# A change to a kernel

A Trainium2 kernel in raw Bass. Each change is traced through the code before it is run; then its result is given, and at the end why.

## The inputs

From the reference program:

~~~python
D_MODEL = 1024
BATCH = 1
SEQ = 256
DEPTH = 1
ATTN_HEADS = 8
ATTN_KV_HEADS = 2
ATTN_GROUP = ATTN_HEADS // ATTN_KV_HEADS
ATTN_HEAD_DIM = 64
ATTN_WIDTH = ATTN_HEADS * ATTN_HEAD_DIM
KV_WIDTH = ATTN_KV_HEADS * ATTN_HEAD_DIM
WINDOW = 128
ATTN_BLOCK = 128
HGRN_HEADS = 4
HGRN_DK = 128
HGRN_DV = 128
HGRN_WIDTH = HGRN_HEADS * HGRN_DK
HGRN_V_WIDTH = HGRN_HEADS * HGRN_DV
HGRN_CHUNK = 32
N_BRANCHES = 2
IN_WIDTH = ATTN_WIDTH + 2 * KV_WIDTH + 2 * HGRN_WIDTH + 2 * HGRN_V_WIDTH + N_BRANCHES * D_MODEL
PEER_HEADS = 8
PEER_N_KEYS = 128
PEER_N_EXPERTS = PEER_N_KEYS * PEER_N_KEYS
PEER_KEY_DIM = 128
PEER_TOPK = 16
PEER_TOKEN_BLOCK = 128
EPS = 1e-6
MASK_VALUE = -1e30
N_MEM = 256
D_MIX = D_MODEL
D_A = D_MIX // 4
D_B = D_MIX // 4
D_C = D_MIX // 2
H_A = 4
H_B = 4
H_C = 4
DH_A = D_A // H_A
DH_B = D_B // H_B
DH_C = D_C // H_C
CHUNK = 128
CONV_B = 31
CONV_C = 4
CONV_F = 3
N_XHEADS = 4
DH_X = D_MODEL // N_XHEADS
D_FF = ((8 * D_MODEL // 3 + 255) // 256) * 256
def setup_inputs(seed=0):
    out = dict(first_inputs(seed))
    for name, value in second_inputs(seed + 1).items():
        if name != "x":
            out[name + "_2"] = value
    return out
def setup_inputs(seed=0):
    import zlib
    import numpy as np
    out = dict(_drawn_inputs(seed))
    spreads = {}
    factors = {'hgrn_lb_logits': 3.351,
     'norm_mix_g_2': 2.989,
     'b_igate_2': 64.0,
     'ln_a_g_2': 8.0,
     'ln_a_b_2': 8.0,
     'conv_b_b_2': 4.061,
     'gn_b_g_2': 8.0,
     'gn_b_b_2': 8.0,
     'conv_c_b_2': 3.574,
     'hn_c_g_2': 7.824,
     'skip_c_2': 8.0,
     'norm_x_g_2': 8.0,
     'norm_mem_g_2': 8.0,
     'norm_ffn_g_2': 11.962,
     'conv_f_b_2': 17.227,
     'final_g_2': 7.844}
    for name, (base, spread) in spreads.items():
        noise = np.random.default_rng([zlib.crc32(name.encode()), seed]).standard_normal(out[name].shape)
        drawn = base * np.exp(spread * noise) if base else spread * noise
        out[name] = __import__('jax').numpy.asarray(drawn.astype(out[name].dtype))
    for name, factor in factors.items():
        out[name] = (out[name] * factor).astype(out[name].dtype)
    return out
~~~

## The kernel

This version passes the check below. Parts that the changes do not touch are left out, as marked.

~~~python
from contextlib import ExitStack
import numpy as np
import concourse.bass as bass
from concourse import mybir
ALU = mybir.AluOpType
ACT = mybir.ActivationFunctionType
F32 = mybir.dt.float32
F32R = mybir.dt.float32r
BF16 = mybir.dt.bfloat16
F16 = mybir.dt.float16
U32 = mybir.dt.uint32
I32 = mybir.dt.int32
AX = mybir.AxisListType.X
P = 128
D = 1024
T = 256
TB = 2
KD = D // P
# ... lines 19 to 23 left out
NRAW = 4
NSPL = 3
# ... lines 26 to 31 stand in the diff
    ("w_in_g", 16),
    ("w_ap", 4),
# ... lines 34 to 49 left out
    ("w_down", 22),
]
# ... lines 52 to 58 stand in the diff
CON2 = [
    ("mean64", 128), ("mean128", 128), ("ones", 128), ("causal", 128), ("sel", 512), ("lng", 256), ("lnb", 256),
# ... lines 61 to 63 left out
def offsets(table):
# ... lines 65 to 69 left out
KOFF, NKEEP = offsets(KEEP)
# ... lines 71 to 74 left out
BASE, NU = {}, 0
for _name, _k in STREAMS:
    BASE[_name] = NU
    NU += _k
def pair_table():
# ... lines 80 to 86 left out
    last, freed, first, n = [], [], {}, {"ev_act": 0, "ev_dve": 0}
    for name, a, b, size, by in stages:
        first[name] = len(last)
# ... lines 90 to 93 left out
    return last, freed, first
# ... lines 95 to 101 stand in the diff
    return BASE["w2_t"] + 6 <= slot < BASE["w2_t"] + 14
# ... lines 103 to 118 left out
U1_STEPS = (1,) * 13 + (2,)
SEMS = """
hi lo_dve lo_pool w acc0 acc1 acc2 ev_act ev_dve
n_sq n_sum n_rstd n_scaled n_scaled0 n_tr n_hi n_lo r_add r_part final half
sig lb_dve lb_act at_bias at_pe at_act at_dve hi_ev hg_pe hg_act hg_dve mg_sum mg_hi mg_lo
sc_pe sc_act rt_pe rt_act rt_dve g_og g_pe g_mul ca_hi ca_lo
wsT wg_hi wg_lo gr_pe gr_act gr_dve ma_pe ma_act ma_dve ma_pool mb_pe mb_act mb_dve mc_pe mc_act mc_dve
# ... lines 126 to 131 stand in the diff
        self.sem, self.n = sem, 0
    def __call__(self, ins):
        self.n += 1
        return ins.then_inc(self.sem, 1)
class Side:
# ... lines 137 to 150 left out
            self.step()
# ... lines 152 to 158 stand in the diff
            return c.enter_context(nc.sbuf_tensor(name, [P, n], dt))
        def sem(name):
            return ctx.enter_context(nc.semaphore(name))
        banks = [ctx.enter_context(nc.psum_tensor(f"bank{i}", [P, 512], F32)) for i in range(8)]
# ... lines 163 to 166 left out
        xres = sb("xres", 2048)
        hTh = sb("hTh", 2048, F32R)
        hTl = sb("hTl", 2048, F32R)
        small = sb("small", 256)
# ... lines 171 to 182 left out
        first_cut = (sb("first_h", 2 * T, F32R), sb("first_l", 2 * T, F32R))
# ... lines 184 to 186 left out
        with ExitStack() as c:
            A2 = sb("A2", 32768, c=c)
        with ExitStack() as c:
            R3 = (sb("R3h", 4096, F32R, c), sb("R3l", 4096, F32R, c))
            A3 = sb("A3", 24576, c=c)
        A4 = sb("A4", 8192)
# ... lines 193 to 198 stand in the diff
        def pick(tile, at, table):
            def f(name, a=0, b=None):
                o, n = table[name]
                return tile[:, at + o + a:at + o + (n if b is None else b)]
            return f
        def t3(ap, a):
            return ap.rearrange("p (a b) -> p a b", a=a)
# ... lines 206 to 213 left out
        def a2(at, n):
            return A2[:, at:at + n]
        at0 = NCON2 + D + 1536
# ... lines 217 to 219 left out
        K_ = pick(keep, 0, KOFF)
        ident = K_("ident")
        hTv = (t3(hTh[:, :], KD), t3(hTl[:, :], KD))
# ... lines 223 to 276 left out
        keys = a2(26112, 2048)
        val = a2(30208, 256)
        idx = a2(30464, 256)
        idxf = a2(30720, 256)
        best = a2(30976, 128)
        posu = a2(31104, 384)
# ... lines 283 to 289 stand in the diff
            return t3((hTh, hTl)[part][:, :], 8)[:, n % 8, :]
        memx = a3(0, 2048)
        mscr = a3(2048, 2048)
        yT = two(sub(R3, 0, 2048), 8)
        mT = two(sub(R3, 2048, 4096), 8)
        assert 8192 + at0 + 2048 <= 256 * 61 and 8192 + at0 + 4096 <= 256 * 72
        C2 = pick(A3, 0, OFF2)
        gfin = A3[:, NCON2:NCON2 + D]
        wc = A3[:, NCON2 + D:NCON2 + D + 1536].rearrange("p (q h e) -> p q h e", q=3, h=4)
        kT2 = t3(memx, 8)
# ... lines 300 to 350 left out
        def pe_program(e):
# ... lines 352 to 358 left out
            def mm(o, l, r, st=True, sp_=True):
                return e.matmul(o, l, r, start=st, stop=sp_, skip_group_check=True)
            def three(o, a, b, start, stop):
                mm(o, a[0], b[0], start, False)
                mm(o, a[0], b[1], False, False)
                return mm(o, a[1], b[0], False, stop)
# ... lines 365 to 443 left out
            def norm_head(j, src, u0, spins):
# ... lines 445 to 451 left out
                bk = 4 + pair[0] % 3
                use(bk)
                spin(spins[2], 7)
                for i in range(2):
                    wv = two(unit(u0 + i), KD)
                    for k in range(KD):
# ... lines 458 to 461 left out
                        ins = three(banks[bk][:, 256 * i:256 * i + 256], [z[:, k, :] for z in wv],
                                    [z[:, k, :] for z in hTv], k == 0, k == KD - 1)
# ... lines 464 to 467 left out
                free[bk] = (s[by], n_ev)
# ... lines 469 to 475 stand in the diff
                    wv = [z.rearrange("p (n k c) -> p n k c", n=per, k=K) for z in unit(i)]
                    for j in range(per):
                        n = u * per + j
                        q = pair[0]
                        bk = 4 + q % 3
                        if n % 2 == 0:
                            use(bk)
# ... lines 483 to 490 stand in the diff
                            by, n_ev = PAIR_FREED[q]
                            free[bk] = (s[by], n_ev)
                            pair[0] += 1
                    ins.then_inc(s["w"], 1)
                    if after:
                        after(u)
                    side.step(steps[(i + 1) % len(steps)])
            def lin_A(u0, src, K, N, bks, ready, pair=True, split=None):
# ... lines 499 to 508 left out
                units = K // per
                for u in range(units - 2 if pair else units):
                    ready(u * per)
                    wv = [t3(z, per) for z in unit(u0 + u)]
                    block(u, 0, wv)
                    mid.step()
                    block(u, 1, wv).then_inc(s["w"], 1)
# ... lines 516 to 523 left out
                block(units - 1, 0, wb).then_inc(s["acc0"], 1)
                if nh == 2:
                    block(units - 2, 1, wa, 0)
                    block(units - 1, 1, wb, 0).then_inc(s["acc1"], 1)
                    if split is not None:
                        for c in range(2):
                            if c:
                                e.wait_ge(s["r_add"], 4 * split + 1)
# ... lines 532 to 543 left out
                    else:
                        block(units - 2, 1, wa, 1).then_inc(s["w"], 1)
                        block(units - 1, 1, wb, 1).then_inc(s["w"], 1)
                else:
                    block(units - 2, 1, wa).then_inc(s["w"], 1)
                    block(units - 1, 1, wb).then_inc(s["w"], 1)
                side.step()
            def attention(blk):
# ... lines 552 to 554 left out
                for h2 in range(4):
                    use(h2)
                    pb = t3(banks[h2][:, :], 2)
# ... lines 558 to 597 left out
            def hgrn_inner(z):
                e.wait_ge(s["hg_dve"], 12)
                bk = (7, 3)[z]
# ... lines 601 to 634 left out
            def hgrn():
# ... lines 636 to 660 left out
                for z in range(2):
                    e.wait_ge(s["hg_act"], 8 + z)
                    use(1 + z)
                    mm(banks[1 + z][:, :], C1("mean128"), h_sq[:, z * 512:(z + 1) * 512]).then_inc(s["hg_pe"], 1)
                    free[1 + z] = (s["hg_dve"], 22 + z)
                yield
            def routing(b):
                for _ in range(29):
                    yield
                e.wait_ge(s["rt_dve"], 4 * b + 2)
                use(b)
                for q, z in enumerate([sel_i[0], sel_i[1], bex]):
                    ins = tr(banks[b][:, q * P:(q + 1) * P], z)
                ins.then_inc(s["rt_pe"], 1)
                free[b] = (s["rt_dve"], 4 * b + 3)
                yield
# ... lines 677 to 684 stand in the diff
                    use(bk)
                    for q in range(OB):
                        for j in range(2):
                            ins = mm(banks[bk][:, q * 64:(q + 1) * 64], o1[:, q // 2, :, q % 2], o2[:, q // 2, j, :, q % 2],
# ... lines 689 to 842 left out
            def cross_scores(h2, b):
                e.wait_ge(s["ev_act"], PAIR_FREED[PAIR["w_xq"] + 2 * h2 + 1][1])
                use(b)
                pb = t3(banks[b][:, :], 2)
# ... lines 847 to 892 left out
            wv = [t3(z, KD) for z in unit(i)]
# ... lines 894 to 896 left out
            wv = [t3(z, KD) for z in unit(i + 1)]
# ... lines 898 to 916 left out
            lin_A(BASE["w_out"], mrg, KD, D, (0, 1, 2, 3), lambda k: e.wait_ge(s["mg_lo"], k // 2 + 1),
# ... lines 918 to 921 left out
            for b in range(TB):
                for g in range(4):
                    e.wait_ge(s["ev_act"], PAIR_FREED[PAIR["w_pq"] + 2 * g + 1][1])
                    use(g)
                    for q in range(4):
                        ins = mm(banks[g][:, q * P:(q + 1) * P], qT[:, 4 * g + q, b * P:(b + 1) * P],
                                 keys[:, (4 * g + q) * P:(4 * g + q + 1) * P])
# ... lines 929 to 938 stand in the diff
                if n == 62:
# ... lines 940 to 942 left out
                both = [n] if n < 126 else [126, 127]
# ... lines 944 to 949 stand in the diff
                                 [z[:, h * 512:(h + 1) * 512] for z in w], m == 0, m == 127)
# ... lines 951 to 957 left out
                else:
                    ins.then_inc(s["acc0"], 1)
                    down(1, 126, 0)
                    down(1, 127, 0).then_inc(s["acc1"], 1)
                    down(1, 126, 1).then_inc(s["w"], 1)
                    down(1, 127, 1).then_inc(s["w"], 1)
                side.step()
                if n == 72:
                    side.lists[0].append(mem_norm())
            for i in range(4):
                free[i] = (s["r_add"], 4 + i + 1)
            side.lists[0].append(bridge())
# ... lines 970 to 981 left out
            for i in range(2):
                wv = [t3(z, 4) for z in unit(BASE["w2_v"] + i)]
# ... lines 984 to 1024 left out
            lin_A(BASE["w_down"], aF, 22, D, (0, 1, 2, 3), lambda k: e.wait_ge(s["ff_lo"], k + 1), split=4)
        def act_program(e):
# ... lines 1027 to 1029 left out
            def act(o, i, func, **kw):
                return e.activation(o, i, func, **kw)
# ... lines 1032 to 1038 left out
            def squares(src, scratch, b, h):
                o = b * D + h * 512
                act(scratch[:, o:o + 512], src[:, o:o + 512], ACT.Square, scale=float(D ** -0.5),
                    accum_out=small[:, 4 * b + h:4 * b + h + 1]).then_inc(s["n_sq"], 1)
# ... lines 1043 to 1047 left out
            def part_squares(r, scratch):
                for b, h, n in ((0, 0, 512), (0, 1, 512), (1, 0, 512), (1, 1, 256)):
# ... lines 1050 to 1054 left out
                    act(scratch[:, o:o + n], xres[:, o:o + n], ACT.Square, scale=float(D ** -0.5),
                        accum_out=small[:, 4 * b + h:4 * b + h + 1]).then_inc(s["n_sq"], 1)
# ... lines 1057 to 1073 left out
            def lin_T(u0, units, evict, after=None, per=1, steps=(1,)):
                for u in range(units):
                    i = u0 + u
                    hi(i + 2)
                    if (u + 1) * per % 2 == 0:
                        q = pair[0]
                        e.wait_ge(s["w"], i + 1)
                        evict((u + 1) * per - 2, t3(banks[4 + q % 3][:, :], 2))
                        pair[0] += 1
                    if after:
                        after(u)
                    side.step(steps[(i + 1) % len(steps)])
# ... lines 1086 to 1124 left out
            def hgrn():
# ... lines 1126 to 1141 left out
                for b in range(TB):
                    e.wait_ge(s["hg_pe"], b + 3)
                    act(kdT[:, b], t3(banks[b][:, :], 4), ACT.Copy).then_inc(s["hg_act"], 1)
# ... lines 1145 to 1156 left out
                e.wait_ge(own.sem, own.n)
# ... lines 1158 to 1161 left out
                act(yhT[0].rearrange("p a b -> p (a b)"), yo, ACT.Copy).then_inc(s["hg_act"], 1)
                yield
            def late_gates():
# ... lines 1165 to 1170 left out
                for n in range(8):
# ... lines 1172 to 1175 left out
                    e.wait_ge(s["ev_act"], PAIR_FREED[PAIR["w_in_g"] + n][1])
                    act(z, z, ACT.Sigmoid).then_inc(s["sig"], 1)
                    yield
            def routing(b):
                for _ in range(21):
                    yield
                e.wait_ge(s["rt_dve"], 4 * b + 1)
                act(bex, bex, ACT.Exp).then_inc(s["rt_act"], 1)
                yield
                for _ in range(8):
                    yield
# ... lines 1187 to 1196 stand in the diff
                for b in range(TB):
                    for h in range(2):
                        squares(memx, mscr, b, h)
                        yield
# ... lines 1201 to 1218 left out
            def gate_rows():
# ... lines 1220 to 1223 left out
                e.wait_ge(own.sem, own.n)
# ... lines 1225 to 1233 left out
            def mixer_a():
# ... lines 1235 to 1237 left out
                act(yT[0][:, 0:2, :], t3(vg, 2), ACT.Copy).then_inc(s["ma_act"], 1)
                side.marks.add("y_a")
                yield
            def mixer_b():
# ... lines 1242 to 1252 left out
                e.wait_ge(own.sem, own.n)
# ... lines 1254 to 1349 left out
            def copy_to(dst, n0=0):
                return lambda n, pb: act(dst[:, n0 + n:n0 + n + 2, :], pb, ACT.Copy).then_inc(s["ev_act"], 1)
# ... lines 1352 to 1356 left out
            act(W(0)[0][:, 0:512], raw[0][:, 0:512], ACT.Copy).then_inc(s["hi_half"], 1)
            e.wait_ge(s_raw[0], 16)
            act(W(0)[0][:, 512:UNIT], raw[0][:, 512:UNIT], ACT.Copy).then_inc(s["hi"], 1)
# ... lines 1360 to 1362 left out
            act(W(1)[0][:, 0:512], raw[1][:, 0:512], ACT.Copy).then_inc(s["hi_half"], 1)
            norm_hi_tiles(0, "g_mix", range(3, 6))
            act(W(1)[0][:, 512:UNIT], raw[1][:, 512:UNIT], ACT.Copy).then_inc(s["hi"], 1)
# ... lines 1366 to 1373 left out
            act(av, banks[6][:, 256:512], ACT.Copy).then_inc(s["ev_act"], 1)
            pair[0] += 1
            def take_in(n, pb):
                dst, func = [(q_s, ACT.Silu), (f_s, ACT.Sigmoid), (hg_s, ACT.Copy)][n // 4]
                act(t3(dst, 4)[:, n % 4:n % 4 + 2, :], pb, func).then_inc(s["ev_act"], 1)
# ... lines 1379 to 1383 left out
            for b in range(TB):
                e.wait_ge(s["w"], BASE["w_in_hi"] + 4)
                act(hi_s[:, b * 512:(b + 1) * 512], banks[5 + b][:, :], ACT.Copy).then_inc(s["hi_ev"], 1)
            def take_gate(n, pb):
                act(ga[:, n:n + 2, :] if n < 8 else gh[:, n - 8:n - 6, :], pb, ACT.Copy).then_inc(s["ev_act"], 1)
# ... lines 1389 to 1393 left out
            def merge_hi(n, pb=None):
                if n:
                    e.wait_ge(s["mg_sum"], n // 2)
                    act(mrg[0][:, n - 2:n, :], ga[:, n - 2:n, :], ACT.Copy).then_inc(s["mg_hi"], 1)
# ... lines 1398 to 1407 left out
            for b in range(TB):
                for g in range(4):
                    e.wait_ge(s["sc_pe"], 4 * b + g + 1)
# ... lines 1411 to 1419 stand in the diff
            side.drain()
            def first_cuts(u):
                if u == 64:
# ... lines 1423 to 1428 stand in the diff
                    side.drain()
                cut_acts(n + 2)
                if n == 126:
                    continue
                side.step()
                if n == 72:
                    side.lists[0].append(mem_norm())
            side.lists[0].append(bridge())
            hi(BASE["w_xk"] + 2)
            side.step()
# ... lines 1439 to 1447 left out
            act(wgp[0][:, :], C2("wgate"), ACT.Copy).then_inc(s["wg_hi"], 1)
            def take2(n0):
                def f(n, pb):
# ... lines 1451 to 1454 left out
                    act(dst, pb, func).then_inc(s["ev_act"], 1)
# ... lines 1456 to 1466 left out
            act(vg, banks[4 + pair[0] % 3][:, :], ACT.Gelu).then_inc(s["ev_act"], 1)
# ... lines 1468 to 1530 left out
        def dve_program(e):
# ... lines 1532 to 1534 left out
            def again():
                e.wait_ge(own.sem, own.n)
            def ts(o, i, s1, s2, op0, op1=ALU.bypass):
                if s2 is None:
                    return e.tensor_scalar(o, i, s1, None, op0)
                return e.tensor_scalar(o, i, s1, s2, op0, op1)
            def tt(o, a, b, op):
                return e.tensor_tensor(o, a, b, op)
            def stt(o, a, z, b, op0, op1, **kw):
                return e.scalar_tensor_tensor(o, a, z, b, op0, op1, **kw)
# ... lines 1545 to 1625 left out
            def lin_T(u0, units, evict=None, before=None, per=1, steps=(1,)):
                for u in range(units):
                    i = u0 + u
                    lo(i + 2)
                    if before:
                        before(u)
                    if (u + 1) * per % 2 == 0:
                        q = pair[0]
                        if evict:
                            e.wait_ge(s["w"], i + 1)
                            evict((u + 1) * per - 2, t3(banks[4 + q % 3][:, :], 2))
                        pair[0] += 1
                    side.step(steps[(i + 1) % len(steps)])
# ... lines 1639 to 1691 left out
            def hgrn():
# ... lines 1693 to 1737 left out
                for n in range(7):
                    pb = banks[n % 3]
# ... lines 1740 to 1804 left out
            def routing(b):
# ... lines 1806 to 1829 left out
                tt(t3(bex, 8), bv, bv[:, :, 0:1].to_broadcast([P, 8, 16]), ALU.subtract).then_inc(s["rt_dve"], 1)
# ... lines 1831 to 1851 left out
                tt(t3(bex, 8), t3(bex, 8), scw[:, 392:400].unsqueeze(2).to_broadcast([P, 8, 16]), ALU.mult
                   ).then_inc(s["rt_dve"], 1)
# ... lines 1854 to 1856 left out
                e.tensor_copy(t3(iT[:, :], 3)[:, :, b * P:(b + 1) * P], t3(banks[b][:, 0:384], 3)
                              ).then_inc(s["rt_dve"], 1)
                gt = t3(iT[:, 2 * T + b * P:2 * T + (b + 1) * P], 64)
                e.wait_ge(s["rt_dve"], 4 * b + 3)
# ... lines 1861 to 1863 left out
                own(ts(gt, gt, GATE_UP, None, ALU.mult))
                again()
# ... lines 1866 to 1872 stand in the diff
                o1, o2 = t4(oh1[:, :], OP, P), og[:, :].rearrange("p (m j i r) -> p m j i r", m=OP, j=2, r=2)
# ... lines 1874 to 1880 stand in the diff
                    shape = [P, OP, P, 2]
                    tt(o1, io.unsqueeze(1).to_broadcast(shape), rows.unsqueeze(2).to_broadcast(shape), ALU.is_equal)
                    shape = [P, OP, 64, 2]
                    if G:
                        e.wait_ge(s["g_og"], G)
                    own(tt(eq, io[:, lo64:lo64 + 64, :].unsqueeze(1).to_broadcast(shape),
                           cols_.unsqueeze(2).to_broadcast(shape), ALU.is_equal))
                    shape = [P, OP, 2, 64, 2]
                    again()
# ... lines 1890 to 1913 stand in the diff
                e.wait_ge(s_mem, 32)
# ... lines 1915 to 1940 left out
            def gate_rows():
# ... lines 1942 to 1944 left out
                ts(t0, banks[0][32:36, 0:256], C2("bf")[0:4, :], None, ALU.add).then_inc(s["gr_dve"], 1)
# ... lines 1946 to 1949 left out
                tt(t1, lf, t1, ALU.subtract).then_inc(s["gr_dve"], 1)
# ... lines 1951 to 1973 left out
                ts(t0[:, P:T], pm[:, P:T], -1.0, mm_[:, P - 1:P], ALU.mult, ALU.add).then_inc(s["gr_dve"], 1)
# ... lines 1975 to 2061 left out
            def mixer_c():
# ... lines 2063 to 2094 left out
                for h in range(4):
                    e.wait_ge(s["hd_act"], 11 + h)
                    pb = banks[h]
# ... lines 2098 to 2174 left out
            for b, landed in enumerate([s_in, s_in2]):
                e.wait_ge(landed, 16)
                o = b * D + 512
                stt(scr[:, o:o + 512], xres[:, o:o + 512], 1.0 / D, xres[:, o:o + 512], ALU.mult, ALU.mult,
                    accum_out=small[:, 4 * b + 1:4 * b + 2]).then_inc(s["x_sq"], 1)
# ... lines 2180 to 2185 left out
            tt(l[:, 0:512], raw[0][:, 0:512], h[:, 0:512].bitcast(F32), ALU.subtract).then_inc(s["lo_dve"], 1)
# ... lines 2187 to 2190 left out
            tt(l[:, 512:UNIT], raw[1][:, 512:UNIT], h[:, 512:UNIT].bitcast(F32), ALU.subtract).then_inc(s["lo_dve"], 1)
# ... lines 2192 to 2196 left out
            tt(lbs[:, 8:12], l1, lbs[:, 0:4], ALU.subtract).then_inc(s["lb_dve"], 1)
# ... lines 2198 to 2216 left out
            def merge_a(n, pb):
                e.wait_ge(s["sig"], 3 + n // 2)
                tt(ga[:, n:n + 2, :], ga[:, n:n + 2, :], pb, ALU.mult).then_inc(s["ev_dve"], 1)
            def merge_h(n, pb):
                e.wait_ge(s["sig"], 7 + n // 2)
                tt(gh[:, n:n + 2, :], gh[:, n:n + 2, :], pb, ALU.mult).then_inc(s["ev_dve"], 1)
# ... lines 2223 to 2239 left out
            e.wait_ge(s_rest, 16)
# ... lines 2241 to 2256 stand in the diff
                side.step()
                if n == 72:
                    side.lists[0].append(mem_norm())
            side.lists[0].append(bridge())
            side.step()
            lin_T(BASE["w_xk"], 6)
# ... lines 2263 to 2265 left out
            tt(wgp[1][:, :], C2("wgate"), wgp[0][:, :].bitcast(F32), ALU.subtract).then_inc(s["wg_lo"], 1)
# ... lines 2267 to 2327 left out
            e.wait_ge(s["n_rstd"], 16)
            z = xres[:, D + 512:2 * D]
            stt(z, z, small[:, 6:7], gfin2[:, 512:D], ALU.mult, ALU.mult).then_inc(s["final"], 1)
        def pool_program(e):
            side = Side()
            own = Own(s["own_pool"])
            def lo(i):
                if i < NU and LOW[i][0] == "lo_pool":
                    e.wait_ge(s["hi"], i + 1)
                    h, l = W(i)
                    e.tensor_tensor(l, raw[i % NRAW][:, :], h.bitcast(F32), ALU.subtract).then_inc(s["lo_pool"], 1)
            def rstd(r, blocks=range(TB)):
                for b in blocks:
# ... lines 2341 to 2349 stand in the diff
                e.tensor_tensor(hq, hq, mhalf.to_broadcast([P, 8]), ALU.pow).then_inc(s["hd_pool"], 1)
# ... lines 2351 to 2357 left out
            def mem_norm():
                for _ in range(4):
                    yield
                rstd(2)
# ... lines 2362 to 2367 stand in the diff
            h, l = W(0)
            e.tensor_tensor(l[:, 512:UNIT], raw[0][:, 512:UNIT], h[:, 512:UNIT].bitcast(F32), ALU.subtract
# ... lines 2370 to 2386 left out
            units(BASE["u"], 128)
            for n in range(128):
# ... lines 2389 to 2394 stand in the diff
            lo(BASE["w_xk"] + 2)
            rstd(3)
            rstd(4)
# ... lines 2398 to 2415 left out
            e.wait_ge(s["r_add"], 19)
            e.tensor_tensor(xg[:, D:D + 512], xres[:, D:D + 512], gfin2[:, 0:512], ALU.mult).then_inc(s["f_xd"], 1)
            rstd(7, (1,))
        def sp_program(e):
            def fetch(i):
# ... lines 2421 to 2428 left out
                e.dma_start(raw[i % NRAW][:, :], wdram[name][k]).then_inc(s_raw[i % NRAW], 16)
            def fetch_to(i):
                while at[0] < min(i, NU):
                    fetch(at[0])
                    at[0] += 1
            at = [0]
            e.dma_start(xres[:, 0:D], x[0:P, :]).then_inc(s_in, 16)
            e.dma_start(xres[:, D:2 * D], x[P:2 * P, :]).then_inc(s_in2, 16)
            e.dma_start(keep[:, 0:NFIRST], keep_d[:, 0:NFIRST]).then_inc(s_keep, 16)
            name, k = UNITS[0]
            e.dma_start(raw[0][:, 0:512], wdram[name][k][:, 0:512]).then_inc(s_w0, 16)
            e.dma_start(raw[0][:, 512:UNIT], wdram[name][k][:, 512:UNIT]).then_inc(s_raw[0], 16)
            at[0] = 1
            fetch_to(2)
            e.dma_start(keep[:, NFIRST:NKEEP], keep_d[:, NFIRST:NKEEP]).then_inc(s_rest, 16)
            e.dma_start(A1[:, c0_at:c0_at + NCON0], con0_d).then_inc(s_con0, 16)
            e.dma_start(A1[:, c1_at:c1_at + NCON1], con1_d).then_inc(s_con1, 16)
# ... lines 2446 to 2451 stand in the diff
            for b in range(TB):
                e.dma_start(memx[:, b * D:(b + 1) * D], mem[b * P:(b + 1) * P, :]).then_inc(s_mem, 16)
            fetch_to(BASE["v"] + 72)
            e.dma_start(A3[:, NCON2:NCON2 + D], gf_d.partition_broadcast(P)).then_inc(s_gf, 16)
            fetch_to(BASE["v"] + 78)
            e.dma_start(A3[:, NCON2 + D:NCON2 + D + 1536], w2c_d).then_inc(s_w2c, 16)
            fetch_to(BASE["v"] + 84)
            e.dma_start(A3[:, 0:NCON2], con2_d).then_inc(s_con2, 16)
            fetch_to(BASE["w_up"] + 6)
            e.wait_ge(s["r_add"], 16)
            e.dma_start(gfin2, gf2_d.partition_broadcast(P)).then_inc(s_gf2, 16)
            fetch_to(NU)
# ... lines 2464 to 2467 left out
            e.dma_start(out[P:2 * P, 512:D], xres[:, D + 512:2 * D]).then_inc(s_out, 16)
# ... lines 2469 to 2491 left out
def shape_constants():
# ... lines 2493 to 2498 left out
    return {
        "ident": np.eye(P), "mean128": np.full((P, P), 1.0 / 128),
        "mean64": (i[:, None] // 64 == i[None, :] // 64) / 64.0, "ones": np.ones((P, P)), "dist": dist,
        "wmask": np.where((dist >= 0) & (dist < P), 0.0, NEG),
# ... lines 2503 to 2508 stand in the diff
    per = UNIT // (K * P)
    a = w.reshape(K, P, N, P).transpose(2, 1, 0, 3)
    return np.ascontiguousarray(a.reshape(N // per, per, P, K * P).transpose(0, 2, 1, 3).reshape(N // per, P, -1))
def tiles_A(w):
    K, N = w.shape[0] // P, w.shape[1]
# ... lines 2514 to 2524 left out
def layout(a):
# ... lines 2526 to 2570 left out
    for name, table, off, n in (("keep", KEEP, KOFF, NKEEP), ("con0", CON0, OFF0, NCON0), ("con1", CON1, OFF1, NCON1),
                                ("con2", CON2, OFF2, NCON2)):
        o[name] = fill(off, n, {k: v[k] for k, _ in table})
    o["keys"] = np.ascontiguousarray(a["peer_keys"][0].transpose(3, 1, 0, 2).reshape(P, 2048))
    o["w2c"] = np.concatenate([a[n][0].transpose(1, 0, 2).reshape(P, 512)
# ... lines 2576 to 2581 stand in the diff
    import concourse.bacc as _bacc
    from concourse import mybir as _mybir
# ... lines 2584 to 2587 left out
    arrays = {"x": _np.ascontiguousarray(a["x"][0]), "mem": _np.ascontiguousarray(a["mem_2"][0])}
    arrays.update(o)
    arrays.update(s)
    aps = {k: nc.dram_tensor(f"in_{k}", list(z.shape), _mybir.dt.float32, kind="ExternalInput").ap()
# ... lines 2592 to 2597 stand in the diff
~~~

## The check

Each version is built for the chip and then run in the instruction-level simulator with its race detector on. The run must end, and the outputs must be finite and agree with the reference within bounds. A version can fail by a data race, a semaphore race, a deadlock, NaN or inf, wrong values, a read of memory that it has not written, or a refusal by the build. The simulator fills memory that was never written with NaN and refuses most reads of bytes that still belong to an earlier tile.

## Change 1, to the kernel above

~~~diff
--- before.py
+++ after.py
@@ -26,6 +26,15 @@
 OB = 8
 OP = OB // 2
 GATE_UP = 2.0 ** 15
+NG = 32
+NJ = P // NG
+NPK = P // NJ
+TD = T - NG
+NGRP = TD // OB
+EARLY = 12
+G_DENSE = 70
+REP_AT, GATHER_AT, DOT_AT = 38, 44, 48
+GATHER_V, ACC_V = 56, 60
 STREAMS = [
     ("w_in_t", 18),
     ("w_in_hi", 4),
@@ -52,7 +61,7 @@
 KEEP = [
     ("ident", 128), ("g_mix", 8), ("g_ffn", 8), ("g_mix2", 8), ("g_x2", 8), ("g_mem2", 8), ("g_ffn2", 8),
     ("iota", 128), ("iota16", 16),
-    ("cfw", 66), ("cfb", 22),
+    ("cfw", 66), ("cfb", 22), ("pick", NG),
 ]
 CON1 = [("hmask", 128), ("mean128", 128), ("reset", 1024), ("lb", 8), ("g_hgrn", 1), ("sinks", 8)]
 CON0 = [("dist", 256), ("wmask", 256)]
@@ -95,7 +104,8 @@
 PAIR_LAST, PAIR_FREED, PAIR = pair_table()
 def on_pool(i):
     slot = i - 2
-    if BASE["u"] <= slot < BASE["u"] + 62:
+    z = slot - BASE["u"]
+    if 0 <= z < GATHER_AT or (GATHER_AT <= z < 62 or 72 <= z < DOT_AT + 2 * NPK) and z % 2:
         return True
     if slot == BASE["w_xk"] or i in (BASE["w_pq"] + 1, BASE["w_up"] + 1):
         return True
@@ -126,6 +136,7 @@
 hd_pe hd_act hd_dve hd_pool mask xv_ev cr_pe cr_act cr_dve
 ff_a ff_c ff_g ff_h ff_lo
 own_act own_dve own_pool zeros x_sq hi_half lo_half lo_first f_xg f_xd f_act hd_mask
+pk_idx pk_used pk_act
 """.split()
 class Own:
     def __init__(self, sem):
@@ -152,7 +163,8 @@
     def until(self, mark):
         while mark not in self.marks:
             self.step()
-def build(nc, x, mem, wdram, keep_d, con0_d, con1_d, con2_d, keys_d, w2c_d, gf_d, gf2_d, out):
+def build(nc, x, mem, wdram, keep_d, con0_d, con1_d, con2_d, keys_d, w2c_d, gf_d, gf2_d,
+          gffn_d, utab, out):
     ctx = ExitStack()
     with ctx:
         def sb(name, n, dt=F32, c=ctx):
@@ -193,6 +205,8 @@
         R4 = (sb("R4h", 5632, F32R), sb("R4l", 5632, F32R))
         s = {n: sem(f"s_{n}") for n in SEMS}
         s_raw = [sem(f"s_raw{i}") for i in range(NRAW)]
+        s_pick = [sem(f"s_pick{i}") for i in range(6)]
+        s_gffn = sem("s_gffn")
         s_in, s_in2, s_keep, s_con0, s_con1, s_con2, s_keys, s_w2c, s_gf, s_gf2, s_mem, s_out, s_w0, s_rest = (
             sem(n) for n in ("s_in", "s_in2", "s_keep", "s_con0", "s_con1", "s_con2", "s_keys", "s_w2c", "s_gf", "s_gf2",
                              "s_mem", "s_out", "s_w0", "s_rest"))
@@ -283,7 +297,17 @@
         posf = a2(31488, 256)
         bex = scw[:, 256:384]
         sel_i = [scw[:, 0:128], scw[:, 128:256]]
-        acts = t3(A2[:, :], P)
+        acts = t3(A2[:, 0:P * TD], P)
+        hrep = a2(31744, 1024)
+        pk_acc = hrep
+        pk_idx = small[:, 16:16 + NPK].bitcast(U32)
+        pk_gate, pk_dot, pk_co, pk_f = (small[:, o:o + NPK] for o in (48, 80, 112, 144))
+        def pk_slot(g):
+            return g % 3 if g < EARLY else 3 + g % 3
+        def pk_buf(g):
+            return a2((26112, 27136, 16896, 28672, 29696, 30720)[pk_slot(g)], 1024)
+        def pk_landed(g):
+            return s_pick[pk_slot(g)], 16 * ((g if g < EARLY else g - EARLY) // 3 + 1)
         def cut(part, n):
             if n < 2:
                 return t3(first_cut[part][:, :], 2)[:, n, :]
@@ -469,7 +493,7 @@
                 pair[0] += 1
             def normed(j):
                 return lambda k: e.wait_ge(s["n_lo"], 8 * j + 2 * (k // 2) + 2) if k % 2 == 0 else None
-            def lin_T(u0, units, src, K, first=None, after=None, steps=(1,)):
+            def lin_T(u0, units, src, K, first=None, after=None, steps=(1,), c0=0):
                 per = KD // K
                 for u in range(units):
                     i = u0 + u
@@ -483,8 +507,8 @@
                         for k in range(K):
                             if n == 0 and first:
                                 first(k)
-                            ins = three(banks[bk][:, (n % 2) * 256:(n % 2 + 1) * 256], [z[:, j, k, :] for z in wv],
-                                        [z[:, k, :] for z in src], k == 0, k == K - 1)
+                            ins = three(banks[bk][:, (n % 2) * 256:(n % 2 + 1) * 256 - c0], [z[:, j, k, :] for z in wv],
+                                        [z[:, k, c0:T] for z in src], k == 0, k == K - 1)
                             if 2 * (j * K + k + 1) == KD:
                                 mid.step()
                         if n % 2:
@@ -677,8 +701,8 @@
             def gates(half):
                 o1 = t4(oh1[:, :], OP, P)
                 o2 = og[:, :].rearrange("p (m j i r) -> p m j i r", m=OP, j=2, r=2)
-                for g in range(T // OB):
-                    G = 32 * half + g
+                for g in range(NGRP):
+                    G = NGRP * half + g
                     bk = gate_bank(half, g)
                     yield
                     e.wait_ge(s["g_og"], G + 1)
@@ -929,10 +953,11 @@
                     ins.then_inc(s["sc_pe"], 1)
                     free[g] = (s["sc_act"], 4 * b + g + 1)
             side.lists[0] += [routing(0), routing(1)]
-            lin_T(BASE["u"], 62, hTv, KD, steps=U1_STEPS)
+            lin_T(BASE["u"], 62, hTv, KD, steps=U1_STEPS, c0=NG)
             side.drain()
+            lin_T(BASE["u"] + 62, G_DENSE - 62, hTv, KD, c0=NG)
             side.lists[0] += [gates(0), gates(1)]
-            lin_T(BASE["u"] + 62, 66, hTv, KD)
+            lin_T(BASE["u"] + G_DENSE, P - G_DENSE, hTv, KD, c0=NG)
             for i in range(4):
                 use(i)
             for n in range(128):
@@ -944,6 +969,10 @@
                 wv = [unit(BASE["v"] + m) for m in both]
                 for m in both:
                     e.wait_ge(s["ca_lo"], m + 1)
+                if m == 127:
+                    e.wait_ge(s["pk_used"], 2 * NPK)
+                    for h in range(2):
+                        mm(banks[h][0:NG, :], K_("pick"), pk_acc[:, h * 512:(h + 1) * 512], False, False)
                 def down(b, m, h):
                     w = wv[m - both[0]]
                     return three(banks[2 * b + h][:, :], [cut(z, m)[:, b * P:(b + 1) * P] for z in range(2)],
@@ -1187,10 +1216,10 @@
             def cut_acts(n):
                 if n > 127:
                     return
-                e.wait_ge(s["g_mul"], 32 if n < 64 else 64)
+                e.wait_ge(s["g_mul"], NGRP if n < 64 else 2 * NGRP)
                 if n >= 2:
                     e.wait_ge(s["w"], BASE["v"] + max(n - 7, 0))
-                act(cut(0, n), acts[:, n, :], ACT.Copy).then_inc(s["ca_hi"], 1)
+                act(cut(0, n)[:, NG:T], acts[:, n, :], ACT.Copy).then_inc(s["ca_hi"], 1)
             def mem_norm():
                 e.wait_ge(s_mem, 32)
                 e.wait_ge(s["ca_lo"], 72)
@@ -1411,9 +1440,11 @@
                     act(sc_store[b][:, g * 512:(g + 1) * 512], banks[g][:, :], ACT.Copy).then_inc(s["sc_act"], 1)
             def gelu(n0):
                 def f(n, pb):
-                    if 256 * (n0 + n + 2) > 15872:
+                    if TD * (n0 + n + 2) > 15872:
                         e.wait_ge(s["rt_dve"], 8)
-                    act(acts[:, n0 + n:n0 + n + 2, :], pb, ACT.Gelu).then_inc(s["ev_act"], 1)
+                    if TD * (n0 + n + 2) > 16896:
+                        e.wait_ge(s["pk_used"], EARLY)
+                    act(acts[:, n0 + n:n0 + n + 2, :], pb[:, :, 0:TD], ACT.Gelu).then_inc(s["ev_act"], 1)
                 return f
             side.lists[0] += [routing(0), routing(1)]
             lin_T(BASE["u"], 62, gelu(0), steps=U1_STEPS)
@@ -1423,6 +1454,8 @@
                     cut_acts(0)
                     cut_acts(1)
             lin_T(BASE["u"] + 62, 66, gelu(62), first_cuts)
+            e.wait_ge(s["pk_used"], NPK)
+            act(pk_co, pk_dot, ACT.Gelu).then_inc(s["pk_act"], 1)
             for n in range(128):
                 hi(BASE["v"] + n + 2)
                 if n == 62:
@@ -1866,7 +1899,46 @@
                 own(e.tensor_copy(g2[:, :, 0, :], gt))
                 again()
                 tt(g2[:, :, 1, :], gt, g2[:, :, 0, :], ALU.subtract).then_inc(s["rt_dve"], 1)
-                yield
+                if b == 0:
+                    for j in range(NJ):
+                        q, z = slice(NG * j, NG * j + NG), slice(NPK * j, NPK * j + NPK)
+                        own(stt(pk_f[q, :], sel_i[1][0:NG, z], float(P), sel_i[0][0:NG, z], ALU.mult, ALU.add))
+                        own(e.tensor_copy(pk_gate[q, :], bex[0:NG, z]))
+                    again()
+                    e.tensor_copy(pk_idx, pk_f).then_inc(s["pk_idx"], 1)
+                yield
+            def rep_h(j):
+                q = slice(NG * j, NG * j + NG)
+                if j == 0:
+                    e.wait_ge(s_gffn, 16)
+                    e.wait_ge(s["r_add"], 4)
+                    e.wait_ge(s["n_rstd"], 3)
+                own(stt(hrep[q, :], xres[0:NG, 0:D], small[0:NG, 2:3], hrep[q, :], ALU.mult, ALU.mult))
+            def pick_u(u):
+                if REP_AT <= u < REP_AT + 2 * NJ and (u - REP_AT) % 2 == 0:
+                    rep_h((u - REP_AT) // 2)
+                g, r = divmod(u - DOT_AT, 2)
+                if r == 0 and 0 <= g < NPK:
+                    if g == 0:
+                        again()
+                    e.wait_ge(*pk_landed(g))
+                    z = pk_buf(g)
+                    stt(z, z, 1.0, hrep, ALU.mult, ALU.mult, accum_out=pk_dot[:, g:g + 1]).then_inc(s["pk_used"], 1)
+            def pick_v(n):
+                if n == ACC_V - 2:
+                    e.wait_ge(s["pk_act"], 1)
+                    own(tt(pk_co, pk_co, pk_gate, ALU.mult))
+                i, r = divmod(n - ACC_V, 2)
+                if r == 0 and 0 <= i < NPK:
+                    e.wait_ge(*pk_landed(NPK + i))
+                    again()
+                    z, c = pk_buf(NPK + i), pk_co[:, i:i + 1]
+                    if i == 0:
+                        ins = ts(pk_acc, z, c, None, ALU.mult)
+                    else:
+                        e.wait_ge(s["pk_used"], NPK + i)
+                        ins = stt(pk_acc, z, c, pk_acc, ALU.mult, ALU.add)
+                    ins.then_inc(s["pk_used"], 1)
             def gates(half):
                 lo64 = 64 * half
                 e.wait_ge(s["rt_dve"], 8)
@@ -1874,7 +1946,7 @@
                 eq, io = t4(og_eq[:, :], OP, 64), t3(iota_b[:, :], P)
                 gv = gate2[:, :].rearrange("p (m j r) -> p m j r", j=2, r=2)
                 def build(g):
-                    G, t = 32 * half + g, g * OB
+                    G, t = NGRP * half + g, NG + g * OB
                     if G:
                         e.wait_ge(s["g_pe"], G)
                     rows, cols_ = (z[:, t:t + OB].rearrange("p (m r) -> p m r", r=2) for z in (row_b, col_b))
@@ -1890,24 +1962,29 @@
                     tt(o2, eq.unsqueeze(2).to_broadcast(shape),
                        gv[:, t // 2:t // 2 + OP, :, :].unsqueeze(3).to_broadcast(shape), ALU.mult).then_inc(s["g_og"], 1)
                 def weigh(g):
-                    G, t = 32 * half + g, g * OB
+                    G, t = NGRP * half + g, g * OB
                     e.wait_ge(s["ev_act"], PAIR_FREED[PAIR["u"] + 31 + 32 * half][1])
                     e.wait_ge(s["g_pe"], G + 1)
                     sl = acts[:, lo64:lo64 + 64, t:t + OB]
                     stt(sl, banks[gate_bank(half, g)][:, :].rearrange("p (t i) -> p i t", t=OB), 1.0 / GATE_UP, sl,
                         ALU.mult, ALU.mult).then_inc(s["g_mul"], 1)
-                for g in range(T // OB):
+                for g in range(NGRP):
                     if g:
                         weigh(g - 1)
                     build(g)
                     yield
                     yield
-                weigh(T // OB - 1)
+                weigh(NGRP - 1)
             def cut_acts(n):
                 if n > 127:
                     return
                 e.wait_ge(s["ca_hi"], n + 1)
-                tt(cut(1, n), acts[:, n, :], cut(0, n).bitcast(F32), ALU.subtract).then_inc(s["ca_lo"], 1)
+                if n == 2:
+                    for z in (hTh, hTl):
+                        own(e.memset(t3(z[:, :].bitcast(F32), 8)[:, :, 0:NG], 0.0))
+                    again()
+                tt(cut(1, n)[:, NG:T], acts[:, n, :], cut(0, n)[:, NG:T].bitcast(F32), ALU.subtract
+                   ).then_inc(s["ca_lo"], 1)
             def mem_norm():
                 for _ in range(4):
                     yield
@@ -2241,16 +2318,22 @@
             own(e.tensor_copy(banks[7][:, 0:16], K_("iota16")))
             own(e.tensor_copy(t3(iota_b[:, :], P), K_("iota").unsqueeze(2).to_broadcast([P, P, 2])))
             side.lists[0] += [routing(0), routing(1)]
-            lin_T(BASE["u"], 62, steps=U1_STEPS)
+            lin_T(BASE["u"], 62, before=pick_u, steps=U1_STEPS)
             side.drain()
+            lin_T(BASE["u"] + 62, G_DENSE - 62, before=lambda u: pick_u(u + 62))
             side.lists[0] += [gates(0), gates(1)]
-            lin_T(BASE["u"] + 62, 66)
+            lin_T(BASE["u"] + G_DENSE, P - G_DENSE, before=lambda u: pick_u(u + G_DENSE))
+            for z in first_cut:
+                own(e.memset(t3(z[:, :].bitcast(F32), 2)[:, :, 0:NG], 0.0))
+            again()
             cut_acts(0)
             cut_acts(1)
+            e.wait_ge(s["w"], BASE["v"])
             for n in range(128):
                 lo(BASE["v"] + n + 2)
                 if n == 62:
                     side.drain()
+                pick_v(n)
                 cut_acts(n + 2)
                 if n == 126:
                     continue
@@ -2341,9 +2424,23 @@
                     st = small[:, 4 * b:4 * b + 4]
                     e.wait_ge(s["n_sum"], 2 * r + b + 1)
                     e.tensor_tensor(st[:, 2:3], st[:, 3:4], mhalf, ALU.pow).then_inc(s["n_rstd"], 1)
+            def gather(g):
+                if g == 0:
+                    e.wait_ge(s["pk_idx"], 1)
+                if g == EARLY:
+                    e.wait_ge(s["rt_dve"], 8)
+                if g >= 3 and not EARLY <= g < EARLY + 3:
+                    e.wait_ge(s["pk_used"], g - 2)
+                table, i = (utab, g) if g < NPK else (vtab, g - NPK)
+                e.indirect_dma_start(out=pk_buf(g), out_offset=None, in_=table,
+                                     in_offset=bass.IndirectOffsetOnAxis(ap=pk_idx[:, i:i + 1], axis=0)
+                                     ).then_inc(s_pick[pk_slot(g)], 16)
             def units(u0, n, steps=(1,)):
                 for i in range(u0, u0 + n):
                     lo(i + 2)
+                    g, r = divmod(i - BASE["u"] - GATHER_AT, 2)
+                    if r == 0 and 0 <= g < NPK:
+                        gather(g)
                     side.step(steps[(i + 1) % len(steps)])
             def mixer_c():
                 e.wait_ge(s["hd_dve"], 7)
@@ -2362,6 +2459,7 @@
                 yield
             e.memset(zero_b[:, :], 0.0).then_inc(s["zeros"], 1)
             own(e.memset(mhalf, -0.5))
+            vtab = wdram["v"].rearrange("n p d -> (n p) d")
             e.wait_ge(own.sem, own.n)
             rstd(0)
             e.wait_ge(s["hi"], 1)
@@ -2389,6 +2487,9 @@
                 lo(BASE["v"] + n + 2)
                 if n == 126:
                     continue
+                i, r = divmod(n - GATHER_V, 2)
+                if r == 0 and 0 <= i < NPK:
+                    gather(NPK + i)
                 side.step()
                 if n == 72:
                     side.lists[0].append(mem_norm())
@@ -2446,6 +2547,7 @@
             fetch_to(BASE["w_pq"] + 6)
             e.wait_ge(s["w"], BASE["w_pq"])
             e.dma_start(keys, keys_d).then_inc(s_keys, 16)
+            e.dma_start(hrep, gffn_d.partition_broadcast(P)).then_inc(s_gffn, 16)
             fetch_to(BASE["v"] + 66)
             e.wait_ge(s["w"], BASE["v"] + 61)
             e.wait_ge(s["ca_lo"], 61)
@@ -2503,6 +2605,7 @@
         "hmask": causal & (i[:, None] // 32 == i[None, :] // 32), "causal": causal, "sel": sel.reshape(4, 512),
         "iota": np.broadcast_to(np.arange(P), (P, P)), "iota16": np.broadcast_to(np.arange(16), (P, 16)),
         "reset": np.broadcast_to(np.arange(1024) % 32 != 0, (P, 1024)),
+        "pick": i[:, None] % NG == np.arange(NG)[None, :],
     }
 def tiles_T(w):
     K, N = w.shape[0] // P, w.shape[1] // P
@@ -2576,6 +2679,8 @@
                                for n in ("w_q_c_2", "w_k_c_2", "w_v_c_2")], 1)
     o["gf"] = a["norm_final_g"]
     o["gf2"] = a["final_g_2"]
+    o["gffn"] = a["norm_ffn_g"][0]
+    o["utab"] = np.ascontiguousarray(a["peer_u"][0].reshape(P, P, D).transpose(1, 0, 2)).reshape(P * P, D)
     return s, o
 def kernel(**inputs):
     import numpy as _np
@@ -2592,6 +2697,6 @@
            for k, z in arrays.items()}
     out = nc.dram_tensor("out", [T, D], _mybir.dt.float32, kind="ExternalOutput").ap()
     build(nc, aps["x"], aps["mem"], {k: aps[k] for k in s}, aps["keep"], aps["con0"], aps["con1"], aps["con2"],
-          aps["keys"], aps["w2c"], aps["gf"], aps["gf2"], out)
+          aps["keys"], aps["w2c"], aps["gf"], aps["gf2"], aps["gffn"], aps["utab"], out)
     r = _run(nc, [{f"in_{k}": z for k, z in arrays.items()}], core_ids=[0])
     return r.results[0]["out"].reshape(1, T, D)
~~~

### Trace

1. Hunks in order.
- Constants: NG=32, NJ=4, NPK=32, TD=224, NGRP=28, EARLY=12, G_DENSE=70, and the schedule offsets.
- KEEP gains `pick` (32 columns). `on_pool` leaves odd slots only where gathers run.
- Semaphores `pk_idx`, `pk_used`, `pk_act`, `s_pick` x6 and `s_gffn` are added; `build` takes `gffn_d` and `utab`.
- `acts` becomes `A2[:, 0:P * TD]` = 28672 columns. `hrep` is at 31744; pick buffers are at 26112, 27136, 16896, 28672, 29696, 30720; `small` 16..175 is taken.
- PE: `lin_T` has `c0`, gates run 28 groups per half, and a `pick` matmul goes into banks 0 and 1.
- ACT: cuts write columns 32..255, gelu gets new waits, and there is one GELU on `pk_dot`.
- DVE: index build, `rep_h`, `pick_u`, `pick_v`, memsets of cut columns 0..31.
- Pool: indirect gathers from `utab` and `vtab`. SP: one DMA into `hrep`. Host: `pick`, `gffn`, `utab`.

2. Group counts. `G = NGRP * half + g` gives 0, 27 and 55 on PE and on both DVE paths. ACT waits `g_mul` for 28 or 56. A token group starts at `NG + g * OB`, so g=27 covers 248..255, and `acts` columns run 0..223. PE and DVE both add `gates` after 70 units. These counts agree.

3. Gather index. DVE forms `sel_i[1] * 128 + sel_i[0]` for tokens 0..31; partition 32j+t takes columns 32j..32j+31 of token t. `utab` is transposed to row col*128+row, and `vtab` is "(n p) d", with unit n as the column index and p as the row. `pick[i, t]` is 1 when i % 32 == t, so four partitions sum into each token. `again()` stands before the copy into `pk_idx`, and Pool waits `pk_idx` for 1 at g=0. The indexing holds.

4. Buffer reuse by gathers. Early g=0,1,2 use slots 0,1,2; g=3 waits `pk_used` for 1, the release of g=0. At g=12 the switch to slots 3..5 waits `rt_dve` for 8, which covers the routing scratch at 28672 and above. g=15 waits for 13, the release of g=12. For v, g=32 is slot 5 and waits for 30, the release of g=29, also slot 5. The landing targets are 16 per use of a slot, and each slot has its own semaphore with one gather in flight, which suits the completion rule. ACT's gelu waits `pk_used` for 12 before crossing 16896, so the early buffers are free. What lies at 16896 before routing is left out.

5. `pick_u` order. DOT_AT=48, so dot 0 is at u=48, where `again()` covers `rep_h` at 38, 40, 42 and 44. Dot 31 is at u=110. ACT waits `pk_used` for 32 before the GELU on `pk_dot`. On v, n=54 multiplies by the gate, n=56 starts the accumulation, and n=118 does the last step, which brings `pk_used` to 64. PE waits for 64 at m=127. The chain closes.

6. Is `rep_h` legal? `stt(hrep[q, :], xres[0:NG, 0:D], small[0:NG, 2:3], hrep[q, :], ...)` reads SBUF from partition 0 and, for j=1, from partition 32. The Trainium skill's Vector page says the compiler back end refuses such a `scalar_tensor_tensor` (NCC_IBIR297), and that the pair can hang with a later instruction. On the hang: the next instruction writing SBUF from quadrant 0 differs from the last output quadrant, and the scalar in quadrant 0 against `hrep` in quadrant 1 holds the next instruction as well, so the hang condition is not met. Whether this check's build runs the back end's refusal is not shown. This stays an open risk of H.

7. PE accumulation. The `pick` matmul has start False into `banks[h][0:NG, :]`, after m=0 has set the bits over that bank's columns on those quadrants. Token columns 0..31 of the cuts are zeros: `first_cut` is memset before cut 0, `hTh` and `hTl` before `ca_lo` 3. Those memsets overwrite `hT`, whose last reader is u-phase PE; DVE waits `w` for `BASE["v"]` before the loop. The sum adds to zero. This closes.

8. The stride of `acts` shrank, so what else depends on 256 columns per unit? A2 and R3 plus A3 take the same bytes: R3 is 8192 columns, so A3 starts at A2 column 8192. The unchanged assert reads `8192 + at0 + 2048 <= 256 * 61 and 8192 + at0 + 4096 <= 256 * 72`. Its two ends are `memx = a3(0, 2048)` and `mscr = a3(2048, 2048)`, and the thresholds 61 and 72 match the waits before each is written. The body of `a3` is left out, but the assert and the constants filling A3 up to at0 place `memx` at A2 columns 8192+at0 to 8192+at0+2048.

9. The numbers. `at0 = NCON2 + D + 1536` = NCON2 + 2560. The printed CON2 row alone has 128*4 + 512 + 256 + 256 = 1536 columns, so at0 is at least 4096 and `memx` ends at 14336 or later. Under the old stride 61 units covered 15616 columns, and the assert held. Now 61 units cover 61 * 224 = 13664. Unit 61 is at 13664..13887, unit 62 at 13888..14111, unit 63 at 14112..14335. The assert also caps the start of `memx` at 13568, so its 2048 columns always take in units 61, 62 and 63. The assert still passes because it multiplies by 256.

10. Does another wait cover units 61 and up? SP does `e.wait_ge(s["w"], BASE["v"] + 61)`, `e.wait_ge(s["ca_lo"], 61)`, then the two DMAs into `memx`. `ca_lo` 61 means cuts 0..60 are finished. Cut 61 is read by ACT (`act(cut(0, n)[:, NG:T], acts[:, n, :], ...)`) and then by DVE (`tt(cut(1, n)..., acts[:, n, :], ...)`). `w` at v+61 needs PE units 0..60, whose highest wait is `ca_lo` 61 again. `fetch_to(BASE["v"] + 66)` reaches unit v+65, whose raw slot needs at most the hi and lo of v+61. ACT issues `hi(BASE["v"] + n + 2)` at n=59, ahead of `cut_acts(61)`, and Pool or DVE makes the lo without needing cut 61. Nothing orders the DMA after the reads of units 61..63.

11. Does the same hold for `mscr`? ACT's `mem_norm` waits `ca_lo` for 72 and squares into `mscr`, which ends at 8192 + 4096 + 4096 = 16384 or later, while 72 * 224 = 16128. Unit 72 and perhaps later ones fall inside. DVE's subtraction of a later cut may still be pending. That is the same fault again, met later.

12. Weighing. The `memx` DMA writing A2 bytes that ACT and DVE still read as `acts[:, 61..63, :]` is unordered on every schedule the printed waits allow, and a race detector should report it whether or not the DMA lands late. If the reads came later, mixed memory rows would also give wrong values. The mixed-quadrant `stt` of step 6 would come earlier if the build enforces that rule, but that is less certain. The forecast is a data race between the `memx` load and the cuts of units 61 and up.

Verdict before the run: it fails with a data race (chance of passing: 7 in 100).

### Result

The version failed with a data race.

~~~text
RaceCondition: Single-core race (core 0)
WRITE(A3) without proper synchronization with prior op READ(A2) which is DVE instruction #969, but this WRITE is only synchronized with DVE instructions through #968. The current op is SDMA packets on HWDGE queue of SP (qSPDynamicHW) engines 0,1,2,3,4,5,6,7,8,9,10,11,12,13,14,15 (#273 on engine 0).
Prior Instruction I-13786 : DVE TensorTensor wait:S[s_ca_hi]>=62 out=[dt.float32r@hTl_set+1312:[[2048, 128], [1, 224]]] in=[dt.float32@A2_set+13664:[[32768, 128], [1, 224]], dt.float32@hTh_set+1312:[[2048, 128], [1, 224]]] op=AluOpType.subtract  update:S[s_ca_lo]++1
Current Instruction I-590 :  SP DMACopy wait:S[s_ca_lo]>=61 out=[dt.float32@A3_set+5250:[[24576, 128], [1, 1024]]] in=[dt.float32@in_mem_set:[[1024, 128], [1, 1024]]] queue=qSPDynamicHW mode=Copy oob_is_err=True cce_op=AluOpType.bypass single_packet=False ant_dge_precooked=True  update:S[s_mem]+=16
~~~

## Trying a fix

Step 10 found it: `A3_set+5250` is A2 column 13442, DVE #969 reads unit 61 at 13664, and SP awaits `s_ca_lo` 61. `memx` ends at 15490, inside unit 69: count 70. Step 11's `mscr` ends at 17538, inside unit 78: count 79, hence later `mem_norm` starts.

~~~diff
--- before.py
+++ after.py
@@ -317,5 +317,5 @@
         yT = two(sub(R3, 0, 2048), 8)
         mT = two(sub(R3, 2048, 4096), 8)
-        assert 8192 + at0 + 2048 <= 256 * 61 and 8192 + at0 + 4096 <= 256 * 72
+        assert 8192 + at0 + 2048 <= TD * 70 and 8192 + at0 + 4096 <= TD * 79
         C2 = pick(A3, 0, OFF2)
         gfin = A3[:, NCON2:NCON2 + D]
@@ -992,5 +992,5 @@
                     down(1, 127, 1).then_inc(s["w"], 1)
                 side.step()
-                if n == 72:
+                if n == 75:
                     side.lists[0].append(mem_norm())
             for i in range(4):
@@ -1223,5 +1223,5 @@
             def mem_norm():
                 e.wait_ge(s_mem, 32)
-                e.wait_ge(s["ca_lo"], 72)
+                e.wait_ge(s["ca_lo"], 79)
                 for b in range(TB):
                     for h in range(2):
@@ -1465,5 +1465,5 @@
                     continue
                 side.step()
-                if n == 72:
+                if n == 75:
                     side.lists[0].append(mem_norm())
             side.lists[0].append(bridge())
@@ -2339,5 +2339,5 @@
                     continue
                 side.step()
-                if n == 72:
+                if n == 75:
                     side.lists[0].append(mem_norm())
             side.lists[0].append(bridge())
@@ -2492,5 +2492,5 @@
                     gather(NPK + i)
                 side.step()
-                if n == 72:
+                if n == 75:
                     side.lists[0].append(mem_norm())
             lo(BASE["w_xk"] + 2)
@@ -2549,7 +2549,7 @@
             e.dma_start(keys, keys_d).then_inc(s_keys, 16)
             e.dma_start(hrep, gffn_d.partition_broadcast(P)).then_inc(s_gffn, 16)
-            fetch_to(BASE["v"] + 66)
-            e.wait_ge(s["w"], BASE["v"] + 61)
-            e.wait_ge(s["ca_lo"], 61)
+            fetch_to(BASE["v"] + 75)
+            e.wait_ge(s["w"], BASE["v"] + 70)
+            e.wait_ge(s["ca_lo"], 70)
             for b in range(TB):
                 e.dma_start(memx[:, b * D:(b + 1) * D], mem[b * P:(b + 1) * P, :]).then_inc(s_mem, 16)
~~~

Counts 70 and 79 cover every unit under `memx` and `mscr`. Fetching to v+75 keeps SP's wait satisfiable. Starting `mem_norm` at 75 makes its first ACT step fall at n=76, after `cut_acts(78)`, so count 79 can arrive. Three fewer side steps remain before the loop ends, and left-out generator bodies could depend on that. A later fault in the gather or `pick` path may also have been hidden. Chance of passing: 74 in 100.

The patched version passed the check.

The run confirms that the race is gone; it was not made on a chip. The patch cures the fault: 70 and 79 are the smallest counts that cover `memx` and `mscr`. The memory load now waits for nine more units, and `mem_norm` is added three units later. The raised `w` count and the `mscr` wait were not tested alone. `fetch_to(BASE["v"] + 72)` now fetches nothing and could be dropped.

## Why change 1 failed

A load must follow the last read of the bytes it overwrites; the message and the code's semaphores give that rule. Before the change units 0..60 ended at column 15616, past the end of `memx`, so a count of 61 covered the load. The assert kept its literal 256 and went on passing.

A chip could be harmed too (not run): ACT's cut 69 waits `w` at `BASE["v"] + 62`, while the load needs only 61, so memory rows can replace activations not yet read.

The trace in hindsight. The first forecast was right. Steps 9 and 10 decided it and hold: 61 units no longer reach the end of `memx`, and no other wait covers cut 61.

Step 5 misreads `GATHER_V, ACC_V = 56, 60`: the gate is multiplied in at n=58 and the accumulation runs from n=60 to n=122. That is still before PE's wait at m=127, so the step's conclusion stands.

Step 9 could only bound `at0`: at least 4096, and at most 5376 by its cap of 13568 on the start of `memx`. The message gives 5250, which fits step 8's reading that A3 starts at A2 column 8192. Step 11's `mscr` fault follows from the printed waits, though the message does not show it: 72 * 224 = 16128 lies below the end of `mscr`.

Step 6's doubt is settled for this check only: both the failing and the patched version hold the mixed-quadrant `stt`, and both were built and run, though the Vector page says the compiler back end refuses such an instruction. On a chip that is not run.

To carry over. When a change alters the per-unit stride of a buffer that another tile overlays, recompute with the new stride every wait count and assert guarding the overlay, including literals such as `256 * 61` that the diff does not touch.
